# A change to a kernel

A Trainium2 kernel in raw Bass. Each change is traced through the code before it is run; then its result is given, and at the end why.

## The inputs

From the reference program:

~~~python
D_MODEL = 1024
BATCH = 1
SEQ = 2048
DEPTH = 1
CHUNK = 64
D_MIX = D_MODEL
HEAD_DIM = 64
NORM_EPS = 1e-6
RWKV_WIDTH = D_MIX // 2
RWKV_HEADS = RWKV_WIDTH // HEAD_DIM
DECAY_LORA = 32
ICLR_LORA = 32
GATE_LORA = 96
RWKV_COLS = 3 * RWKV_WIDTH + DECAY_LORA + ICLR_LORA + GATE_LORA
GN_EPS = 64e-5
ATT_WIDTH = D_MIX - RWKV_WIDTH
ATT_Q_HEADS = ATT_WIDTH // HEAD_DIM
ATT_KV_HEADS = 2
ATT_GROUP = ATT_Q_HEADS // ATT_KV_HEADS
WINDOW = 128
WINDOW_CHUNKS = WINDOW // CHUNK
KEY_BAND = WINDOW_CHUNKS * CHUNK
ATT_COLS = (ATT_Q_HEADS + 2 * ATT_KV_HEADS) * HEAD_DIM
IN_COLS = RWKV_COLS + ATT_COLS
REL_BUCKETS = 32
REL_MAX_DIST = 128
NEG_INF = -1e30
N_GROUPS = 4
EXPERTS_PER_GROUP = 8
N_EXPERTS = N_GROUPS * EXPERTS_PER_GROUP
TOP_K = 2
D_EXPERT = D_MODEL // 2
ROW_BLOCK = 128
kernel_name = "hybrid_rwkv7_swa_sink_hmoe_block"
~~~

The reference program's inputs, by name, type and shape:

~~~text
x: float32 [1, 2048, 1024]
c: float32 [1, 1024]
ada_w: float32 [1, 1024, 6144]
ada_b: float32 [1, 6144]
norm1_g: float32 [1, 1024]
w_in: float32 [1, 1024, 2464]
rwkv_shift_mix: float32 [1, 1696]
rwkv_w0: float32 [1, 512]
rwkv_w2: float32 [1, 32, 512]
rwkv_a0: float32 [1, 512]
rwkv_a2: float32 [1, 32, 512]
rwkv_g2: float32 [1, 96, 512]
rwkv_k_k: float32 [1, 512]
rwkv_k_a: float32 [1, 512]
rwkv_r_k: float32 [1, 8, 64]
rwkv_ln_w: float32 [1, 512]
rwkv_ln_b: float32 [1, 512]
q_norm_g: float32 [1, 64]
k_norm_g: float32 [1, 64]
attn_sinks: float32 [1, 8]
rel_bias: float32 [32, 8]
w_out: float32 [1, 1024, 1024]
norm2_g: float32 [1, 1024]
router_grp_w: float32 [1, 1024, 4]
router_grp_b: float32 [1, 4]
router_exp_w: float32 [1, 1024, 32]
router_exp_b: float32 [1, 32]
exp_w1: float32 [1, 32, 1024, 512]
exp_w3: float32 [1, 32, 1024, 512]
exp_w2: float32 [1, 32, 512, 1024]
~~~

## The kernel

This version passes the check below. Parts that the changes do not touch are left out, as marked.

~~~python
from contextlib import ExitStack
import numpy as np
import concourse.bass as bass
from concourse import mybir
F32 = mybir.dt.float32
I32 = mybir.dt.int32
U32 = mybir.dt.uint32
ALU = mybir.AluOpType
ACT = mybir.ActivationFunctionType
AX = mybir.AxisListType
D = 1024
T = 2048
P = 128
NT = T // P
KD = D // P
CHUNK = 64
# ... lines 17 to 25 left out
QH, KVH = 8, 2
# ... lines 27 to 34 left out
REL_PITCH = 256
NG, EG, NE, FE = 4, 8, 32, 512
NR = NG + NE
LANES = 4
LR = P // LANES
# ... lines 40 to 46 stand in the diff
PIECE_LOADS = (NLOAD - NLOAD // 2, NLOAD // 2)
LEVELS = (1, 2, 4, 8, 16, 32)
ADA_PIECES = (0, 1, 2, 3, 4, 5, 6, 7, 8, 9, 10, 11)
MOD1 = 4
MOD_COLS = {0: ("b1", 0), 1: ("b1", 4), 2: ("s1", 0), 3: ("s1", 4), 6: ("b2", 0), 7: ("b2", 4), 8: ("s2", 0), 9: ("s2", 4)}
MOD_GATES = {4: ("gt1", 0), 5: ("gt1", 512), 10: ("gt2", 0), 11: ("gt2", 512)}
COLS = {}
# ... lines 54 to 58 left out
NCOLS = _at
# ... lines 60 to 72 left out
NCONST = _at
# ... lines 74 to 79 left out
NPK = _at
# ... lines 81 to 122 left out
        self.nc, self.ctx, self.sems = nc, ctx, {}
# ... lines 124 to 138 left out
        at = uses.index(use)
# ... lines 140 to 158 left out
class Arena:
    def __init__(self, tensor, at=0):
        self.tensor, self.at = tensor, at
    def take(self, width):
        a = self.tensor[:, self.at:self.at + width]
        self.at += width
        return a
def split(ap, a):
    return ap.rearrange("p (a b) -> p a b", a=a)
def per_channel(col, n):
    p, k = col.shape
    return col.unsqueeze(2).to_broadcast([p, k, n])
def setup(nc, S, ps, V, ins, dram):
# ... lines 172 to 174 left out
    with nc.Block() as block:
        @block.sync
        def _(sp):
# ... lines 178 to 188 left out
        def _(act):
# ... lines 190 to 206 left out
        def _(pe):
# ... lines 208 to 224 left out
        def _(pool):
# ... lines 226 to 235 left out
        def _(dve):
# ... lines 237 to 259 left out
    for kk in range(KD // LANES):
# ... lines 261 to 267 left out
        mm = pe.matmul(out[:, 4 * i:4 * i + 4], rows[:, P * i:P * i + P], every32[:, 0:4], start=True, stop=True)
    return mm
def add_cols(dve, V, n, sums):
    name, at = MOD_COLS[n]
    lo = COLS["ada_b"][0] + 4 * ADA_PIECES[n]
# ... lines 273 to 275 left out
    for _ in range(n):
# ... lines 277 to 279 left out
def pass1(nc, S, ps, V, W, ins, dram, nt):
    B = Banks(S, "a", USES1, nt, ahead=("xT", "r", "k", "v", "lora", "q", "kv"))
    bank = {b: ps[i] for b, i in BANK1.items()}
    k, col, row, pk = V["k"], V["col"], V["row"], V["pk"]
    ident = k("ident")
# ... lines 285 to 303 left out
    with nc.Block() as block:
# ... lines 305 to 311 left out
            def store(t, b):
                S.wait(sp, "ya", t + 1)
                sp.sem_inc(S["passed"], 1)
                B.wait_read(sp, "T0", "tokK", t)
                sp.dma_start(dram["mid"][bass.ds(t, 1)].rearrange("a p n -> (a p) n"), V["pk_all"]).then_inc(S["stored"], 16)
                if isinstance(t, int) and t == nt - 2:
                    B.wait_full(sp, "A0", "q", nt - 1)
                    sp.wait_ge(S["stored"], 16 * (nt - 1))
                    for n in range(2):
                        load_pack(sp, S, W, dram, n, n)
                    sp.dma_start(W["w_router"], ins["w_router"].rearrange("(k p) n -> p k n", p=P)).then_inc(S["w_out"], 16)
                    sp.dma_start(W["gt1"], ins["gate_b"][:, 0:D].to_broadcast([P, D])).then_inc(S["gate_b"], 16)
# ... lines 324 to 470 left out
        def _(act):
# ... lines 472 to 524 left out
            def ew1(t, b):
                S.wait(act, "ew3", t)
                for name, use, out, bias in (("C0", "zw", "sw", "w0"), ("C1", "za", "sa", "a0")):
                    B.wait_full(act, name, use, t)
                    for c in range(CC):
                        a = act.activation(V[out][:, P * c:P * c + P], bank[name][:, P * c:P * c + P], ACT.Sigmoid,
                                           bias=col(bias)[:, c:c + 1])
# ... lines 532 to 553 left out
            def att3(g):
                def go(t, b):
                    S.wait(act, "negm", 2 * t + g + 1)
                    B.wait_full(act, "T1", "P1" if g == 0 else "P0", t - 1 + g)
                    for i in range(4):
                        h = 4 * g + i
                        act.activation(V["Pm_v"][:, i, :], V["L"][:, i, :], ACT.Exp,
                                       bias=V["negm"][:, h:h + 1], accum_out=V["sm"][:, h:h + 1])
# ... lines 562 to 577 left out
        def _(pool):
# ... lines 579 to 607 left out
        def _(dve):
# ... lines 609 to 646 left out
            def kk(t, b):
                fk = V["f"][b][:, CC:2 * CC, :]
                dve.tensor_tensor(split(V["kk"], CC), fk, per_channel(V["nk_k"], P), ALU.mult).then_inc(S["kkr"], 1)
# ... lines 650 to 670 left out
                dve.tensor_tensor(q4(AR[:, :, 0, :]), V["kk"].rearrange("p (c q n) -> p c q n", c=CC, q=2),
                                  Pb[:, :, 0:64].rearrange("p (c q) n -> p c q n", q=2), ALU.mult)
# ... lines 673 to 716 left out
            def att5(t, b):
# ... lines 718 to 723 left out
                dve.tensor_tensor(split(pk["ya"], QH), split(bank["C2"][:, :], QH), per_channel(V["den"], HD), ALU.mult).then_inc(S["ya"], 1)
            run(dve, {"norm": norm, "ev_r": ev("r"), "ev_k": ev("k"), "ev_v": ev("v"), "ev_lora": ev("lora"),
# ... lines 726 to 739 stand in the diff
    V["row"] = lambda n: V["rows"][:, ROWS[n][0]:ROWS[n][1]]
    for name in ("s1", "b1"):
        V[name] = a.take(KD)
    V["omka"], V["nk_k"] = a.take(CC), a.take(CC)
# ... lines 744 to 757 left out
        V[name] = a.take(w)
# ... lines 759 to 763 left out
        V[name] = a.take(w)
# ... lines 765 to 769 left out
        V[name] = a.take(w)
# ... lines 771 to 781 left out
        V[name] = s.take(w)
# ... lines 783 to 793 left out
def views2(V, arena, total):
    a = Arena(arena, V["base_end"])
    for name, w in (("w_out", KD * D), ("w_router", KD * NR), ("gt1", D), ("pk0", NPK), ("pk1", NPK), ("MT", 4 * CHUNK * H),
                    ("XX", 2 * C), ("Z", C), *((f"ET{l}", C) for l in _LV), ("G", C), ("U0", C),
                    ("WT", C), ("U", C), ("Stmp", C // 2), ("mu", 8), ("var", 8), ("rsy", 8), ("yc", C), ("sqy", C),
# ... lines 799 to 805 stand in the diff
            for hot in ("oh0", "oh1", "ohs"):
                V["2" + hot] = a.take(NT * NE)
        if name == "ET1":
            V["2yT_last"] = arena[:, a.at:a.at + D]
# ... lines 810 to 815 stand in the diff
        W[n] = split(W[n], H)
    W["XX"] = W["XX"].rearrange("p (g o n) -> p g o n", g=2, o=2)
# ... lines 818 to 826 left out
        W[n] = W[n].bitcast(U32)
    return W
def pass2(nc, S, ps, V, W, ins, dram, nt):
    B = Banks(S, "b", USES2, nt, ahead=sum((USES2[b] for b in ("Z0", "Z1", "X0", "X1", "YE")), ()),
              not_last={"O0": ("yT", "o"), "O1": ("yT", "o")})
    bank = {b: ps[i] for b, i in BANK2.items()}
    k, row = V["k"], V["row"]
    ident, level = k("ident"), split(k("level"), len(LEVELS))
    MT, XX, Z, ET = W["MT"], W["XX"], W["Z"], W["ET"]
    X, XT = (lambda rows, h: XX[rows, h // 4, 0, CHUNK * (h % 4):CHUNK * (h % 4) + CHUNK],
# ... lines 837 to 842 left out
    MODS = len(ADA_PIECES) - MOD1
# ... lines 844 to 862 left out
        def tile(t, parity, lo=-1, hi=2, upto=None):
# ... lines 864 to 870 left out
        tile(0, 0, lo=0)
# ... lines 872 to 879 left out
    with nc.Block() as block:
        @block.sync
        def _(sp):
            def load(n, b):
# ... lines 884 to 886 left out
            def residual(t, b):
                S.wait(sp, "x1_out", 16 * t)
                S.wait(sp, "xn2", t)
                sp.dma_start(W["x1"], dram["x"][bass.ds(t * P, P), :]).then_inc(S["xres"], 16)
            def residual_last(t, b):
                B.wait_full(sp, "O0", "yT", t - 1)
                sp.dma_start(x1_of(t), dram["x"][t * P:t * P + P, :]).then_inc(S["xres_last"], 16)
            def store_x1(t, b):
                S.wait(sp, "x1", t + 1)
                sp.dma_start(dram["x1"][bass.ds(t * P, P), :], x1_of(t)).then_inc(S["x1_out"], 16)
            def store_xn2(t, b):
                S.wait(sp, "xn2", t + 1)
                sp.dma_start(dram["xn2"][bass.ds(t * P, P), :], W["xn2"]).then_inc(S["xn2_out"], 16)
            def mod(i):
# ... lines 901 to 909 stand in the diff
            sp.dma_start(W["w_out"], ins["w_out"].rearrange("(k p) n -> p k n", p=P)).then_inc(S["w_out"], 16)
# ... lines 911 to 917 stand in the diff
        def _(pe):
            def wait_pack(n, b):
                S.wait(pe, f"pack{b}", 16 * (n // 2) + 16 if isinstance(n, int) else 8 * (n - b) + 16)
            def M(g):
                def go(n, b):
# ... lines 923 to 926 left out
                    pe.sem_inc(S["passed"], 1)
# ... lines 928 to 940 left out
            def blocks(name, lhs, rhs, heads, at=0, first=True, last=True):
                if first:
                    pe.sem_inc(S["passed"], 1)
# ... lines 944 to 985 left out
                pe.sem_inc(S["passed"], 1)
# ... lines 987 to 1001 left out
                pe.sem_inc(S["passed"], 1)
# ... lines 1003 to 1008 left out
            def scan(q, part):
                rows = chunk[q]
# ... lines 1011 to 1018 left out
                    pe.sem_inc(S["passed"], 1)
# ... lines 1020 to 1038 left out
                    pe.sem_inc(S["passed"], 1)
# ... lines 1040 to 1048 left out
                        pe.sem_inc(S["passed"], 1)
# ... lines 1050 to 1148 left out
        def _(act):
# ... lines 1150 to 1183 left out
            def h2T(t, b):
# ... lines 1185 to 1187 left out
                for c in range(4):
                    a = act.activation(W["h2T"][:, c, :], bank["O0"][:, P * c:P * c + P], ACT.Identity,
                                       scale=V["s2"][:, c:c + 1], bias=V["b2"][:, c:c + 1])
# ... lines 1191 to 1206 left out
        def _(pool):
# ... lines 1208 to 1228 left out
                pool.tensor_tensor(W["rs2"], W["ms2"], V["minus_half"][:, 0:1], ALU.pow).then_inc(S["rs2"], 1)
# ... lines 1230 to 1234 left out
        def _(dve):
# ... lines 1236 to 1260 left out
            def scan(q):
                rows = slice(64 * q, 64 * q + 64)
# ... lines 1263 to 1307 left out
            def res(n0):
                def go(t, b):
                    cols = slice(512 * n0, 512 * n0 + 512)
                    if t == nt - 1:
                        dve.wait_ge(S["xres_last"], 16)
                        dve.wait_ge(S["last_out"], n0 + 1)
                        dve.tensor_tensor(W["tmp"][:, cols], bank[f"X{n0}"][:, :], W["gt1"][:, cols], ALU.mult)
                    else:
                        S.wait(dve, "xres", 16 * t + 16)
                        B.wait_full(dve, f"O{n0}", "o", t)
# ... lines 1318 to 1320 left out
                    if n0 == 1:
                        i.then_inc(S["x1"], 1)
                return go
            def h2T(t, b):
                B.wait_full(dve, "O1", "hT", t)
# ... lines 1326 to 1329 left out
            def ss2(t, b):
                S.wait(dve, "ss2", t + 1)
                dve.tensor_scalar(W["ms2"], W["ss2"], 1.0 / D, 1e-6, ALU.mult, ALU.add).then_inc(S["ms2"], 1)
            def norm2(t, b):
                S.wait(dve, "rs2", t + 1)
# ... lines 1335 to 1340 stand in the diff
                B.wait_full(dve, "O0", "rt", t)
                rl = bank["O0"][:, 256:256 + NR]
                dve.tensor_tensor(W["g8"][:, 0:NG], rl[:, 0:NG], rb[:, 0:NG], ALU.add)
# ... lines 1344 to 1366 left out
                dve.tensor_copy(V["idx"][:, bass.ds(2 * t, 2)], W["ei8"][:, 0:2])
# ... lines 1368 to 1378 left out
                dve.tensor_tensor(W["pre"][:, after], W["pre"][:, at], W["ohs"][:, at], ALU.add)
                dve.tensor_copy(V["top_w"][:, bass.ds(2 * t, 1)], W["w0_"])
                dve.tensor_tensor(V["top_w"][:, bass.ds(2 * t + 1, 1)], W["w0_"], W["de"], ALU.mult)
            def mod(i):
# ... lines 1383 to 1388 left out
                if i >= 1:
# ... lines 1390 to 1397 left out
                        add = dve.tensor_tensor(g, g, bank["O1"][:, :], ALU.add)
                    add.then_inc(S["mod_added"], 1)
                if i == MODS:
# ... lines 1401 to 1429 stand in the diff
    for name in ("row_tok", "row_y", "need", "load", "nblk"):
        W[name] = W[name].bitcast(I32)
    a = Arena(arena, V["base_end"])
    for name in ("oh0", "oh1", "ohs", "pre"):
        W[name] = V["2" + name]
# ... lines 1435 to 1437 left out
        W[name] = a.take(w)
    for name in ("cnt", "nbi", "eb"):
        W[name] = a.take(NE)
# ... lines 1441 to 1443 left out
        W[name] = W["hT"][:, 2 * NT * i:2 * NT * i + 2 * NT]
    for i, name in enumerate(("qf", "q2", "q3", "nq")):
        W[name] = W["hT"][:, 10 * NT + i:10 * NT + i + 1]
    W["pstart"] = W["hT"][:, 10 * NT + 4:10 * NT + 4 + NE]
    for name in ("qi", "qend", "jq", "seg_at", "seg_end", "live", "start", "key", "apart", "at0",
                 "wait0"):
        W[name] = a.take(1)
    W["an"], W["less"] = a.take(2), a.take(3)
# ... lines 1452 to 1472 stand in the diff
    FH = FE // 2
    with nc.Block() as block:
        @block.sync
        def _(sp):
            for r in range(2):
                sp.sem_inc(S[f"piece{r}"], 16)
            sp.wait_ge(S["tables"], 1)
            nblk = sp.value_load(W["nblk"][0:1, 0:1], min_val=1, max_val=NB)
            def load(u, r):
                src = sp.value_load(W["load"][0:1, bass.ds(2 * u + r, 1)], min_val=0, max_val=NE * PIECES - 1)
                dst = sp.value_load(W["load"][0:1, bass.ds(2 * u + (NLOAD + r), 1)], min_val=0, max_val=DUMP + PIECE)
                free = sp.value_load(W["load"][0:1, bass.ds(2 * u + (2 * NLOAD + r), 1)], min_val=1,
                                     max_val=PIECES * NB + 1)
                sp.wait_ge(S[f"piece{r}"], 16 * u + 16)
                sp.wait_ge(S["phases"], free)
                sp.sem_inc(S["passed"], 1)
                sp.dma_start(W["slots"][:, bass.ds(dst, PIECE)],
                             ins["wex"][bass.ds(src, 1)].rearrange("a p n -> (a p) n"),
                             cond=free < nblk * PIECES + 1).then_inc(S[f"piece{r}"], 16)
            with sp.Fori(0, NLOAD // 2) as u:
                for r in range(2):
                    load(u, r)
            load(NLOAD // 2, 0)
# ... lines 1496 to 1520 stand in the diff
            pe.matmul(ps[1][:, 0:NE], k("ones"), W["pre"][:, NT * NE:], start=True, stop=True)
            pe.matmul(ps[1][0:NE, NE:NE + 1], W["pre"][:, NT * NE:], k("ones")[:, 0:1], start=True, stop=True).then_inc(S["rank"], 1)
            pe.matmul(ps[0][:, :], k("before"), W["ohs"], start=True, stop=False)
            pe.matmul(ps[0][:, :], k("ones"), W["pre"][:, 0:NT * NE], start=False, stop=True).then_inc(S["rank"], 1)
# ... lines 1525 to 1529 left out
            pe.matmul(ps[3][0:1, 0:NB], k("ones")[:, 0:1], W["up_to"], start=True, stop=True).then_inc(S["summed_up"], 1)
            idle_products(pe, ps[7], ident, 3)
            pe.wait_ge(S["asked"], 3)
            for i in range(3):
                for p in range(PIECES):
                    mm = pe.matmul(ps[4][0:1, NLOAD * i:NLOAD * i + NLOAD], W["val"][:, PIECES * i + p:PIECES * i + p + 1],
                                   W["hot"][:, NLOAD * p:NLOAD * p + NLOAD], start=(p == 0), stop=(p == PIECES - 1))
            mm.then_inc(S["summed_up"], 1)
            pe.sem_inc(S["phases"], 1)
            idle_products(pe, ps[7], ident, 8)
# ... lines 1540 to 1628 stand in the diff
                dve.drain()
            dve.engine_nop().then_inc(S["pre"], 1)
            dve.tensor_copy(W["part"], k("cand")[:, 2:3])
            dve.tensor_copy(W["iota"], k("iota_l"))
# ... lines 1633 to 1655 left out
            dve.tensor_copy(W["nblk"], W["qf"])
# ... lines 1657 to 1696 left out
            do(dve.tensor_copy(W["at"][0:1, 1:], ps[3][0:1, 0:NB]))
# ... lines 1698 to 1710 left out
            need = W["needf"][0:1, :].rearrange("o (p r b) -> o p r b", p=PIECES, r=2)
# ... lines 1712 to 1718 left out
            dve.tensor_scalar(W["need"][0:1, :], W["needf"][0:1, :], 16.0, 16.0, ALU.mult, ALU.add)
# ... lines 1720 to 1723 left out
            dve.tensor_copy(W["load"][0:1, 0:NLOAD], ps[4][0:1, 0:NLOAD])
            dve.tensor_copy(W["load"][0:1, 2 * NLOAD:], after)
            dve.drain()
            do(dve.scalar_tensor_tensor(W["spare"][0:1, :], after, W["wait0"][0:1, 0:1], W["odd"][0:1, 0:NLOAD], ALU.is_ge,
                                        ALU.mult))
            dve.tensor_tensor(W["load"][0:1, NLOAD:2 * NLOAD], to, W["spare"][0:1, :], ALU.add).then_inc(S["tables"], 1)
# ... lines 1730 to 1739 left out
            dve.tensor_scalar(W["lo"], W["desti"], LR - 1, None, ALU.bitwise_and)
            do(dve.tensor_scalar(W["hi"], W["desti"], 5, None, ALU.arith_shift_right))
            dve.tensor_copy(W["lof"], W["lo"])
            do(dve.tensor_copy(W["hif"], W["hi"]))
# ... lines 1744 to 1746 left out
            dve.scalar_tensor_tensor(W["hif"], W["lane"], W["nq"][:, 0:1], W["hif"], ALU.mult, ALU.add)
            do(dve.scalar_tensor_tensor(W["lof"], W["lane"], float(LR), W["lof"], ALU.mult, ALU.add))
            dve.tensor_tensor(W["tok_t"], W["tok_t"], W["lof"], ALU.subtract)
            for u in range(2 * NT // COLS_PER_TURN):
                cols = slice(COLS_PER_TURN * u, COLS_PER_TURN * u + COLS_PER_TURN)
# ... lines 1752 to 1841 stand in the diff
        W = views2(V, arena, total)
        assert V["w_in_at"][0] <= V["base_end"] + KD * D and V["base_end"] + KD * (D + NR) + D + 2 * NPK <= V["w_in_at"][1]
        pass1(nc, S, ps, V, W, ins, dram, nt)
# ... lines 1845 to 1847 left out
        W = views3(V, arena, total)
        experts(nc, S, ps, V, W, ins, dram)
        combine(nc, S, V, W, dram)
def expert_pieces(w1, w3, w2):
    up = np.stack([w.reshape(NE, 2, KD // 2, P, 2, FE // 2) for w in (w1, w3)], 5)
    up = up.transpose(0, 1, 3, 2, 4, 5, 6).reshape(NE, 2, P, PIECE)
    down = w2.reshape(NE, 1, FE // P, P, D).transpose(0, 1, 3, 2, 4).reshape(NE, 1, P, PIECE)
# ... lines 1855 to 1860 left out
def host_arrays(inputs):
    a = {n: np.asarray(v) for n, v in inputs.items()}
    cols = np.zeros((P, NCOLS), np.float32)
    def col(name, v):
        v = v.reshape(-1)
        lo, hi = COLS[name]
# ... lines 1867 to 1873 left out
    rows = np.concatenate([a[n].reshape(-1) for n in ("rwkv_ln_w", "rwkv_ln_b", "q_norm_g", "k_norm_g", "attn_sinks",
                                                      "router_grp_b", "router_exp_b")])[None, :]
    b = a["ada_b"].reshape(6, D)
    consts, onehot = shape_constants()
# ... lines 1878 to 1881 left out
            "w_router": np.concatenate([a["router_grp_w"][0], a["router_exp_w"][0]], 1),
            "wex": expert_pieces(a["exp_w1"][0], a["exp_w3"][0], a["exp_w2"][0])}
# ... lines 1884 to 1890 stand in the diff
    program(nc, ins, out)
    result = run_bass_kernel_spmd(nc, [arrays], core_ids=[0])
    return result.results[0]["out"].reshape(1, T, D)
~~~

## The check

Each version is built for the chip and then run in the instruction-level simulator with its race detector on. The run must end, and the outputs must be finite and agree with the reference within bounds. A version can fail by a data race, a semaphore race, a deadlock, NaN or inf, wrong values, a read of memory that it has not written, or a refusal by the build. The simulator fills memory that was never written with NaN and refuses most reads of bytes that still belong to an earlier tile.

## Change 1, to the kernel above

~~~diff
--- before.py
+++ after.py
@@ -40,7 +40,7 @@
 NB = -(-((2 * T + NE * (LR - 1)) // LR) // LANES)
 FULL_BLOCKS = NB - NT
 assert FULL_BLOCKS > 0
-COLS_PER_TURN = 8
+COLS_PER_TURN = 4
 PIECES = 3
 PIECE = 4096
 NLOAD = PIECES * (NE + LANES - 1)
@@ -726,14 +726,14 @@
                       "att1": att1, "kk": kk, "ew2": ew2, "ew3": ew3, "tok1": tok("tokB"), "tok2": tok("tokV"),
                       "att3_0": att3(0), "att3_1": att3(1), "att4_0": att4(0), "att4_1": att4(1), "att5_1": att5})
 def views(nc, ctx):
-    total = 53200
-    arena = ctx.enter_context(nc.sbuf_tensor("arena", [P, total], F32))
-    V = {}
+    total = 53204
+    arena = ctx.enter_context(nc.sbuf_tensor("arena", [P, total + 2 * D], F32))
+    V = {"rows1": arena[:, total:total + D], "gt2": arena[:, total + D:]}
     a = Arena(arena)
-    for name, w in (("idx", 2 * NT), ("top_w", 2 * NT), ("s2", KD), ("b2", KD), ("consts", NCONST), ("cols", NCOLS),
+    for name, w in (("idx", 2 * NT), ("top_w", 2 * NT), ("res_w", 2 * NT), ("s2", KD), ("b2", KD), ("consts", NCONST), ("cols", NCOLS),
                     ("rows", NROWS)):
         V[name] = a.take(w)
-    V["keep_end"] = 4 * NT + 2 * KD + P
+    V["keep_end"] = 6 * NT + 2 * KD + P
     V["slots_end"] = V["keep_end"] + LANES * PIECES * PIECE
     V["k"] = lambda n: V["consts"][:, CONSTS[n][0]:CONSTS[n][1]]
     V["col"] = lambda n: V["cols"][:, COLS[n][0]:COLS[n][1]]
@@ -799,7 +799,7 @@
                     ("vb", C), ("yT", D), ("lr", P), ("tmp", D), ("x1", D), ("xn2", D), ("h2T", D), ("junk2", D), ("ss2", 1),
                     ("ms2", 1), ("rs2", 1), ("g8", 8), ("m8", 8), ("i8", 8), ("gid", 1), ("ngm", 1), ("ge", 4), ("gs", 1),
                     ("ex", NE), ("eq", NE), ("off", NE), ("e8", 8), ("ei8", 8), ("dd", 1), ("de", 1), ("w0_", 1),
-                    ("pre", (NT + 1) * NE), ("ada0", KD * 512), ("ada1", KD * 512), ("mod0", 512), ("mod1", 512), ("gt2", D)):
+                    ("pre", (NT + 1) * NE), ("ada0", KD * 512), ("ada1", KD * 512), ("mod0", 512), ("mod1", 512)):
         if name == "mod0":
             assert a.at <= V["slots_end"]
             a.at = V["slots_end"]
@@ -810,6 +810,7 @@
         V["2" + name] = a.take(w)
     assert a.at <= total, a.at
     W = {n[1:]: v for n, v in V.items() if n[0] == "2"}
+    W["gt2"] = V["gt2"]
     for n in ("w_out", "w_router", "yT", "yT_last", "h2T"):
         W[n] = split(W[n], KD)
     for n in ("MT", "Z", *(f"ET{l}" for l in _LV)):
@@ -901,9 +902,6 @@
                 if i + 2 < MODS:
                     sp.wait_ge(S["ada_used"], MOD1 + i + 1)
                     load_ada(sp, S, W["ada"], ins, MOD1 + i + 2)
-                if i == MODS:
-                    sp.wait_ge(S["mod_added"], MOD1 + MODS)
-                    sp.dma_start(dram["gates"], W["gt2"]).then_inc(S["gates_out"], 16)
             load_ada(sp, S, W["ada"], ins, MOD1)
             sp.wait_ge(S["stored"], 16 * nt)
             load_ada(sp, S, W["ada"], ins, MOD1 + 1)
@@ -911,7 +909,6 @@
             sp.dma_start(W["gt2"], ins["gate_b"][:, D:].to_broadcast([P, D])).then_inc(S["gate_b"], 16)
             run(sp, {**mods(mod), "load": load, "yT": residual, "yTa": residual_last, "res1": store_x1, "norm2": store_xn2})
             sp.wait_ge(S["zero_row"], 16)
-            sp.wait_ge(S["gates_out"], 16)
             sp.wait_ge(S["xn2_out"], 16 * nt)
             sp.wait_ge(S["x1_out"], 16 * nt)
         @block.tensor
@@ -1335,6 +1332,7 @@
                 S.wait(dve, "xn2_out", 16 * t)
                 B.wait_full(dve, "O1", "hT", t - 1)
                 dve.tensor_scalar(W["xn2"], x1_of(t), W["rs2"][:, 0:1], None, ALU.mult).then_inc(S["xn2"], 1)
+                dve.tensor_tensor(V["res_w"][:, bass.ds(2 * t, 1)], W["ms2"], W["rs2"], ALU.mult)
             def route(t, b):
                 rb = row("rb")
                 S.wait(dve, "de", t)
@@ -1401,29 +1399,32 @@
                     dve.drain()
                     dve.scalar_tensor_tensor(V["s2"], V["s2"], 1.0, V["col"]("n2g"), ALU.add, ALU.mult).then_inc(S["mod2"], 1)
             dve.memset(W["pre"][:, 0:NE], 0.0)
+            dve.memset(V["res_w"], 0.0)
             dve.wait_ge(S["g8_fill"], 1)
             run(dve, {**mods(mod), "Ma": M(0), "Mb": M(1), **{f"Z{l}": Zl(l) for l in _LV}, "Wi": Wstep, "S0a": scan(0),
                       "S1a": scan(1), "mean": mean, "var": var, "gn1": gn1, "gn2": gn2, "res0": res(0), "res1": res(1), "ss2": ss2,
                       "norm2": norm2, "h2": h2T, "turn_r": route, "pick": pick, "weigh": weigh})
 SLOT = PIECES * PIECE
-FLIGHT = 4
 DUMP = LANES * SLOT - 2 * PIECE
 def views3(V, arena, total):
     W = {}
     a = Arena(arena, V["keep_end"])
     W["slots"] = a.take(LANES * SLOT)
     for name, w in (("xT", D), ("h", FE), ("hT", FE), ("xg", D), ("tok_t", 2 * NT), ("lof", 2 * NT), ("hif", 2 * NT),
-                    ("row_tok", NB + 1), ("row_y", NB + 1), ("idx_now", 1), ("idx_y", 1), ("need", 2 * PIECES * NB), ("load", 3 * NLOAD), ("nblk", 1)):
+                    ("row_tok", NB + 2), ("row_y", NB + 2), ("idx_now", 1), ("idx_y", 1), ("w_now", 1), ("res_now", 1), ("need", 2 * PIECES * NB), ("load", 3 * NLOAD), ("nblk", 1)):
         W[name] = a.take(w)
     h_at = V["keep_end"] + LANES * SLOT + D
-    W["ysb"] = arena[:, h_at:h_at + D]
-    assert COLS_PER_TURN * (NB + 1) <= D // 2 and COLS_PER_TURN * P <= D
-    W["lo_hot"] = [split(w, COLS_PER_TURN) for w in (W["xT"], W["ysb"])]
-    W["hi_hot"] = [split(W["xg"][:, D // 2 * i:D // 2 * i + COLS_PER_TURN * (NB + 1)], COLS_PER_TURN) for i in range(2)]
-    W["tokf"] = W["xg"][:, D - NB - 1:]
-    W["part"] = W["xg"][:, D // 2 - P - 1:D // 2 - P]
-    assert COLS_PER_TURN * (NB + 1) + P <= D // 2
-    W["iota"] = W["xg"][:, D // 2 - P:D // 2]
+    tables_at = h_at + 2 * FE + D
+    W["gated"] = arena[:, h_at:h_at + D]
+    W["row_w"] = arena[:, tables_at:tables_at + NB]
+    W["row_res"] = arena[:, tables_at + NB:tables_at + 2 * NB]
+    W["ring"] = [W["xg"], V["rows1"], V["gt2"]]
+    W["gt2"] = V["gt2"]
+    HOTS = 3 * COLS_PER_TURN * NB
+    assert 2 * NB <= 6 * NT and 2 * HOTS <= D and 2 * COLS_PER_TURN * P <= D and P + NB + 3 <= D
+    W["lo_hot"] = [split(W["xT"][:, D // 2 * i:D // 2 * i + COLS_PER_TURN * P], COLS_PER_TURN) for i in range(2)]
+    W["hi_hot"] = [W["xg"][:, HOTS * i:HOTS * i + HOTS].rearrange("p (f c n) -> p f c n", f=3, c=COLS_PER_TURN) for i in range(2)]
+    W["iota"], W["tokf"], W["part"] = (V["rows1"][:, lo:hi] for lo, hi in ((0, P), (P, P + NB + 2), (P + NB + 2, P + NB + 3)))
     assert a.at <= total, a.at
     for name in ("idx_now", "idx_y"):
         W[name] = W[name].bitcast(U32)
@@ -1452,21 +1453,25 @@
     for name in ("nbi", "coli", "desti", "lo", "hi", "qi", "needi"):
         W[name] = W[name].bitcast(I32)
     assert a.at <= total, a.at
-    a = Arena(arena, V["keep_end"])
-    W["slot"] = [a.take(SLOT) for _ in range(LANES)]
-    per_slot = PIECE // D
-    W["x1"] = [W["slot"][t // per_slot][:, D * (t % per_slot):D * (t % per_slot) + D] for t in range(NT)]
-    W["flight"] = [W["slot"][i // 2][:, PIECE * (1 + i % 2):PIECE * (2 + i % 2)] for i in range(FLIGHT)]
-    W["gt2"] = W["slot"][FLIGHT // 2][:, PIECE:PIECE + D]
-    assert FLIGHT // 2 < LANES - 1 and SLOT * (LANES - 1) + PIECE <= DUMP
+    assert 2 * D * NT <= DUMP
+    W["pairs"] = arena[:, V["keep_end"]:V["keep_end"] + 2 * D * NT].rearrange("p (t n) -> p t n", t=NT)
     return W
+def by_threes(eng, nblk, step):
+    with eng.Fori(0, NB // 3) as u:
+        for i in range(3):
+            with eng.If(3 * u + i < nblk):
+                step(3 * u + i, i)
+    for b in range(NB // 3 * 3, NB):
+        with eng.If(nblk > b):
+            step(b, b % 3)
 def experts(nc, S, ps, V, W, ins, dram):
     k = V["k"]
     te = lambda ap: ap.rearrange("p (t e) -> p t e", e=NE)
     ee = te
     idx = V["idx"].rearrange("p (t c) -> p t c", c=2)
     ident = k("ident")
-    bank = dict(zip(("HA", "HB", "HT", "X0", "X1", "Y0", "Y1"), ps))
+    bank = dict(zip(("HA", "HB", "HT", "X", "G0", "Y0", "G1", "Y1"), ps))
+    ring = W["ring"]
     xT, hT, h = split(W["xT"], KD), split(W["hT"], FE // P), W["h"]
     rows = [slice(LR * j, LR * j + LR) for j in range(LANES)]
     slot = [W["slots"][:, SLOT * j:SLOT * j + SLOT] for j in range(LANES)]
@@ -1496,25 +1501,34 @@
         @block.gpsimd
         def _(pool):
             pool.wait_ge(S["row_tok"], 1)
-            def gather(b):
+            def gather(b, n):
                 pool.tensor_copy(W["idx_now"].bitcast(I32), W["row_tok"][:, bass.ds(b, 1)])
                 pool.drain()
-                pool.indirect_dma_start(W["xg"], None, dram["xn2"],
+                pool.indirect_dma_start(ring[n % 3], None, dram["xn2"],
                                         bass.IndirectOffsetOnAxis(ap=W["idx_now"], axis=0)).then_inc(S["xg"], 16)
-            def scatter(b):
-                pool.wait_ge(S["y_read"], b + 1)
+            def scatter(b, n):
+                pool.wait_ge(S["y_done"], b + 2)
                 pool.tensor_copy(W["idx_y"].bitcast(I32), W["row_y"][:, bass.ds(b, 1)])
                 pool.drain()
-                pool.indirect_dma_start(dram["y"], bass.IndirectOffsetOnAxis(ap=W["idx_y"], axis=0), W["ysb"],
+                pool.indirect_dma_start(dram["y"], bass.IndirectOffsetOnAxis(ap=W["idx_y"], axis=0), ring[n % 3],
                                         None).then_inc(S["y_out"], 16)
             nblk = pool.value_load(W["nblk"][0:1, 0:1], min_val=1, max_val=NB)
-            gather(0)
-            with pool.Fori(0, NB) as b:
-                with pool.If(b < nblk):
-                    pool.wait_ge(S["x_turned"], b + 1)
-                    gather(b + 1)
-                    scatter(b)
-            scatter(nblk)
+            gather(0, 0)
+            pool.wait_ge(S["xg"], 16)
+            gather(1, 1)
+            pool.sem_inc(S["y_out"], 16)
+            pool.wait_ge(S["gt2_moved"], 1)
+            def rows_of(b, n):
+                pool.wait_ge(S["y_out"], b * 16 + 16)
+                pool.sem_inc(S["passed"], 1)
+                pool.wait_ge(S["xg"], b * 16 + 32)
+                gather(b + 2, n + 2)
+                scatter(b, n)
+            by_threes(pool, nblk, rows_of)
+            pool.wait_ge(S["y_out"], nblk * 16 + 16)
+            pool.sem_inc(S["passed"], 1)
+            pool.wait_ge(S["xg"], nblk * 16 + 32)
+            pool.sem_inc(S["passed"], 1)
         @block.tensor
         def _(pe):
             pe.wait_ge(S["pre"], 1)
@@ -1540,89 +1554,97 @@
             for u in range(2 * NT // COLS_PER_TURN):
                 pe.wait_ge(S["entries"], u + 1)
                 for i in range(COLS_PER_TURN):
-                    mm = pe.matmul(ps[5][:, 0:NB + 1], W["lo_hot"][u % 2][:, i, :], W["hi_hot"][u % 2][:, i, :],
+                    mm = pe.matmul(split(ps[5][:, 0:3 * NB], 3), W["lo_hot"][u % 2][:, i, :], W["hi_hot"][u % 2][:, :, i, :],
                                    start=(u == i == 0), stop=(u == 2 * NT // COLS_PER_TURN - 1 and i == COLS_PER_TURN - 1))
                 mm.then_inc(S["placed"], 1)
             pe.wait_ge(S["tables"], 1)
             idle_products(pe, ps[7], ident, 16)
-            def turn_x(b):
-                pe.wait_ge(S["xg"], 16 * b + 16)
-                for g in range(2):
-                    for i in range(4):
-                        c = 4 * g + i
-                        mm = pe.transpose(bank[f"X{g}"][:, P * i:P * i + P], W["xg"][:, P * c:P * c + P], ident)
+            def turn_x(b, n, g):
+                if g == 0:
+                    pe.wait_ge(S["xg"], 16 * b + 16)
+                else:
+                    pe.wait_ge(S["xT"], 2 * b + 1)
+                for i in range(4):
+                    c = 4 * g + i
+                    mm = pe.transpose(bank["X"][:, P * i:P * i + P], ring[n % 3][:, P * c:P * c + P], ident)
                 mm.then_inc(S["x_turned"], 1)
             nblk = pe.value_load(W["nblk"][0:1, 0:1], min_val=1, max_val=NB)
-            turn_x(0)
-            with pe.Fori(0, NB) as b:
-                with pe.If(b < nblk):
-                    def weights(p):
-                        for r in range(2):
-                            need = pe.value_load(W["need"][0:1, bass.ds(b + (2 * p + r) * NB, 1)], min_val=16,
-                                                 max_val=16 * PIECE_LOADS[r] + 16)
-                            pe.wait_ge(S[f"piece{r}"], need)
-                    def up(p, g, ks):
-                        for kk in ks:
-                            at = PIECE * p + D * (kk % (KD // 2)) + 2 * FH * g
-                            for j in range(LANES):
-                                mm = pe.matmul(bank[("HA", "HB")[g]][rows[j], :], xT[:, kk, rows[j]],
-                                               slot[j][:, at:at + 2 * FH], start=(kk == 0), stop=(kk == KD - 1))
-                        return mm
-                    def turn_h(g):
-                        pe.wait_ge(S["h"], 2 * b + g + 1)
-                        for c in (2 * g, 2 * g + 1):
-                            mm = pe.transpose(bank["HT"][:, P * c:P * c + P], h[:, P * c:P * c + P], ident)
-                        mm.then_inc(S["h_turned"], 1)
-                    def down(g, n0):
-                        for c in (2 * g, 2 * g + 1):
-                            for j in range(LANES):
-                                at = 2 * PIECE + D * c + 512 * n0
-                                mm = pe.matmul(bank[f"Y{n0}"][rows[j], :], hT[:, c, rows[j]], slot[j][:, at:at + 512],
-                                               start=(c == 0), stop=(c == 3))
-                        return mm
-                    pe.wait_ge(S["xT"], b + 1)
-                    weights(0)
-                    up(0, 0, range(0, 4))
-                    up(0, 1, range(0, 4)).then_inc(S["phases"], 1)
-                    weights(1)
-                    up(1, 0, range(4, 8)).then_inc(S["up"], 1)
-                    up(1, 1, range(4, 8)).then_inc(S["phases"], 1)
-                    turn_h(0)
-                    turn_x(b + 1)
-                    weights(2)
-                    pe.wait_ge(S["hT"], 2 * b + 1)
-                    pe.wait_ge(S["y_read"], b + 1)
-                    down(0, 0)
-                    turn_h(1)
-                    down(0, 1)
-                    pe.wait_ge(S["hT"], 2 * b + 2)
-                    down(1, 0)
-                    down(1, 1).then_inc(S["phases"], 1)
+            def block_of(b, n):
+                def weights(p):
+                    for r in range(2):
+                        need = pe.value_load(W["need"][0:1, bass.ds(b + (2 * p + r) * NB, 1)], min_val=16,
+                                             max_val=16 * PIECE_LOADS[r] + 16)
+                        pe.wait_ge(S[f"piece{r}"], need)
+                def up(p, g, ks):
+                    for kk in ks:
+                        at = PIECE * p + D * (kk % (KD // 2)) + 2 * FH * g
+                        for j in range(LANES):
+                            mm = pe.matmul(bank[("HA", "HB")[g]][rows[j], :], xT[:, kk, rows[j]],
+                                           slot[j][:, at:at + 2 * FH], start=(kk == 0), stop=(kk == KD - 1))
+                    return mm
+                def turn_h(g):
+                    pe.wait_ge(S["h"], 2 * b + g + 1)
+                    for c in (2 * g, 2 * g + 1):
+                        mm = pe.transpose(bank["HT"][:, P * c:P * c + P], h[:, P * c:P * c + P], ident)
+                    mm.then_inc(S["h_turned"], 1)
+                def down(g, n0):
+                    for c in (2 * g, 2 * g + 1):
+                        for j in range(LANES):
+                            at = 2 * PIECE + D * c + 512 * n0
+                            mm = pe.matmul(bank[f"Y{n0}"][rows[j], :], hT[:, c, rows[j]], slot[j][:, at:at + 512],
+                                           start=(c == 0), stop=(c == 3))
+                    return mm
+                pe.wait_ge(S["xT"], 2 * b + 1)
+                pe.sem_inc(S["passed"], 1)
+                weights(0)
+                up(0, 0, range(0, 4))
+                up(0, 1, range(0, 4)).then_inc(S["phases"], 1)
+                pe.wait_ge(S["xT"], 2 * b + 2)
+                pe.sem_inc(S["passed"], 1)
+                weights(1)
+                up(1, 0, range(4, 8)).then_inc(S["up"], 1)
+                up(1, 1, range(4, 8)).then_inc(S["phases"], 1)
+                turn_h(0)
+                turn_x(b + 1, n + 1, 0)
+                weights(2)
+                pe.wait_ge(S["hT"], 2 * b + 1)
+                pe.wait_ge(S["y_read"], b + 1)
+                down(0, 0)
+                turn_h(1)
+                down(0, 1)
+                turn_x(b + 1, n + 1, 1)
+                pe.wait_ge(S["hT"], 2 * b + 2)
+                down(1, 0)
+                down(1, 1).then_inc(S["phases"], 1)
+            turn_x(0, 0, 0)
+            turn_x(0, 0, 1)
+            by_threes(pe, nblk, block_of)
         @block.scalar
         def _(act):
-            def turned_x(b):
-                act.wait_ge(S["x_turned"], b + 1)
-                for c in range(KD):
-                    a = act.activation(xT[:, c, :], bank[f"X{c // 4}"][:, P * (c % 4):P * (c % 4) + P], ACT.Identity,
+            def turned_x(b, g):
+                act.wait_ge(S["x_turned"], 2 * b + g + 1)
+                for i in range(4):
+                    c = 4 * g + i
+                    a = act.activation(xT[:, c, :], bank["X"][:, P * i:P * i + P], ACT.Identity,
                                        scale=V["s2"][:, c:c + 1], bias=V["b2"][:, c:c + 1])
                 a.then_inc(S["xT"], 1)
             act.wait_ge(S["tables"], 1)
             nblk = act.value_load(W["nblk"][0:1, 0:1], min_val=1, max_val=NB)
-            turned_x(0)
+            act.activation(bank["G0"][:, :], W["gt2"][:, 0:512], ACT.Copy)
+            act.activation(bank["G1"][:, :], W["gt2"][:, 512:], ACT.Copy).then_inc(S["gt2_moved"], 1)
+            turned_x(0, 0)
+            turned_x(0, 1)
             with act.Fori(0, NB) as b:
                 with act.If(b < nblk):
                     for g, name in enumerate(("HA", "HB")):
                         if g == 0:
                             act.wait_ge(S["up"], b + 1)
-                            act.wait_ge(S["y_out"], b * 16 + 16)
+                            act.wait_ge(S["y_done"], b + 1)
                         else:
                             act.wait_ge(S["phases"], b * PIECES + 3)
                         act.activation(h[:, FH * g:FH * g + FH], bank[name][:, 0:FH], ACT.Sigmoid).then_inc(S["sg"], 1)
-                    turned_x(b + 1)
-            for t in range(NT):
-                act.dma_start(W["x1"][t], dram["x1"][P * t:P * t + P, :]).then_inc(S[f"x1_in{t // FLIGHT}"], 16)
-            act.wait_ge(S["y_out"], nblk * 16 + 16)
-            act.sem_inc(S["passed"], 1)
+                    turned_x(b + 1, 0)
+                    turned_x(b + 1, 1)
         @block.vector
         def _(dve):
             def do(ins):
@@ -1752,90 +1774,84 @@
                 lo, hi = W["lo_hot"][u % 2], W["hi_hot"][u % 2]
                 if u >= 2:
                     dve.wait_ge(S["placed"], u - 1)
-                dve.tensor_tensor(hi, W["iota"][:, 0:NB + 1].unsqueeze(1).to_broadcast([P, COLS_PER_TURN, NB + 1]),
-                                  per_channel(W["hif"][:, cols], NB + 1), ALU.is_equal)
+                dve.tensor_tensor(hi[:, 0], W["iota"][:, 0:NB].unsqueeze(1).to_broadcast([P, COLS_PER_TURN, NB]),
+                                  per_channel(W["hif"][:, cols], NB), ALU.is_equal)
                 dve.tensor_tensor(lo, W["iota"].unsqueeze(1).to_broadcast([P, COLS_PER_TURN, P]),
                                   per_channel(W["lof"][:, cols], P), ALU.is_equal)
                 dve.drain()
-                dve.tensor_tensor(hi, hi, per_channel(W["tok_t"][:, cols], NB + 1), ALU.mult).then_inc(S["entries"], 1)
+                dve.tensor_tensor(hi[:, 1], hi[:, 0], per_channel(V["top_w"][:, cols], NB), ALU.mult)
+                dve.tensor_tensor(hi[:, 2], hi[:, 0], per_channel(V["res_w"][:, cols], NB), ALU.mult)
+                dve.drain()
+                dve.tensor_tensor(hi[:, 0], hi[:, 0], per_channel(W["tok_t"][:, cols], NB), ALU.mult).then_inc(S["entries"], 1)
             dve.wait_ge(S["placed"], 2 * NT // COLS_PER_TURN)
-            do(dve.tensor_scalar(W["tokf"], ps[5][:, 0:NB + 1], float(2 * T), W["part"], ALU.add, ALU.add))
-            dve.tensor_copy(W["row_y"][:, 1:], W["tokf"][:, 0:NB])
-            do(dve.tensor_copy(W["row_y"][:, 0:1], W["tokf"][:, NB:]))
+            dve.memset(W["tokf"][:, NB:], float(2 * T))
+            do(dve.tensor_scalar(W["tokf"][:, 0:NB], ps[5][:, 0:NB], float(2 * T), W["part"], ALU.add, ALU.add))
+            do(dve.tensor_copy(W["row_y"], W["tokf"]))
             do(dve.tensor_scalar(W["tokf"], W["tokf"], float(2 * T), None, ALU.min))
             do(dve.tensor_copy(W["row_tok"], W["tokf"]))
             dve.tensor_scalar(W["row_tok"], W["row_tok"], 1, None, ALU.arith_shift_right).then_inc(S["row_tok"], 1)
+            dve.tensor_copy(W["row_w"], ps[5][:, NB:2 * NB])
+            dve.tensor_copy(W["row_res"], ps[5][:, 2 * NB:3 * NB])
             nblk = dve.value_load(W["nblk"][0:1, 0:1], min_val=1, max_val=NB)
             dve.sem_inc(S["y_read"], 1)
-            with dve.Fori(0, NB) as b:
-                with dve.If(b < nblk):
-                    for g, name in enumerate(("HA", "HB")):
-                        cols = slice(FH * g, FH * g + FH)
-                        dve.wait_ge(S["sg"], 2 * b + g + 1)
-                        dve.tensor_tensor(h[:, cols], h[:, cols], bank[name][:, 0:FH], ALU.mult)
-                        dve.drain()
-                        dve.tensor_tensor(h[:, cols], h[:, cols], bank[name][:, FH:], ALU.mult).then_inc(S["h"], 1)
-                        dve.wait_ge(S["h_turned"], 2 * b + g + 1)
-                        dve.tensor_copy(hT[:, 2 * g:2 * g + 2, :],
-                                        split(bank["HT"][:, 256 * g:256 * g + 256], 2)).then_inc(S["hT"], 1)
-                    dve.wait_ge(S["phases"], b * PIECES + PIECES + 1)
-                    for n0 in range(2):
-                        i = dve.tensor_copy(W["ysb"][:, 512 * n0:512 * n0 + 512], bank[f"Y{n0}"][:, :])
-                    i.then_inc(S["y_read"], 1)
+            dve.sem_inc(S["y_done"], 1)
+            dve.wait_ge(S["gt2_moved"], 1)
+            def block_of(b, i):
+                dve.tensor_copy(W["w_now"], W["row_w"][:, bass.ds(b, 1)])
+                dve.tensor_copy(W["res_now"], W["row_res"][:, bass.ds(b, 1)])
+                dve.drain()
+                for g, name in enumerate(("HA", "HB")):
+                    cols = slice(FH * g, FH * g + FH)
+                    dve.wait_ge(S["sg"], 2 * b + g + 1)
+                    do(dve.tensor_tensor(h[:, cols], h[:, cols], bank[name][:, 0:FH], ALU.mult))
+                    dve.scalar_tensor_tensor(h[:, cols], h[:, cols], W["w_now"][:, 0:1], bank[name][:, FH:], ALU.mult,
+                                             ALU.mult).then_inc(S["h"], 1)
+                    dve.wait_ge(S["h_turned"], 2 * b + g + 1)
+                    dve.tensor_copy(hT[:, 2 * g:2 * g + 2, :],
+                                    split(bank["HT"][:, 256 * g:256 * g + 256], 2)).then_inc(S["hT"], 1)
+                dve.wait_ge(S["phases"], b * PIECES + PIECES + 1)
+                halves = [slice(512 * n0, 512 * n0 + 512) for n0 in range(2)]
+                for n0, cols in enumerate(halves):
+                    down = dve.tensor_copy(W["gated"][:, cols], bank[f"Y{n0}"][:, :])
+                down.then_inc(S["y_read"], 1)
+                dve.drain()
+                for n0, cols in enumerate(halves):
+                    dve.tensor_tensor(W["gated"][:, cols], W["gated"][:, cols], bank[f"G{n0}"][:, :], ALU.mult)
+                dve.drain()
+                for cols in halves:
+                    row = dve.scalar_tensor_tensor(ring[i][:, cols], ring[i][:, cols], W["res_now"][:, 0:1],
+                                                   W["gated"][:, cols], ALU.mult, ALU.add)
+                row.then_inc(S["y_done"], 1)
+            by_threes(dve, nblk, block_of)
 def combine(nc, S, V, W, dram):
-    buf = [{n: w[:, D * i:D * i + D] for i, n in enumerate(("y0", "y1", "sum", "res"))} for w in W["flight"]]
-    tiles = [(t, t % FLIGHT, t // FLIGHT) for t in range(NT)]
+    pairs = W["pairs"]
     with nc.Block() as block:
         @block.sync
         def _(sp):
-            sp.dma_start(W["gt2"], dram["gates"]).then_inc(S["gt2"], 16)
-            for t, b, u in tiles:
-                if u:
-                    sp.wait_ge(S["summed"], t - FLIGHT + 1)
-                sp.dma_start(W["flight"][b][:, 0:2 * D], dram["y"][2 * P * t:2 * P * t + 2 * P, :].rearrange(
-                    "(p c) n -> p (c n)", c=2)).then_inc(S[f"y_in{b}"], 16)
-            sp.wait_ge(S["gt2"], 16)
+            for g in range(NT // 2):
+                sp.dma_start(pairs[:, 2 * g:2 * g + 2, :], dram["y"][4 * P * g:4 * P * g + 4 * P, :].rearrange(
+                    "(a p c) n -> p a (c n)", a=2, c=2)).then_inc(S[f"y_in{g}"], 16)
             for r in range(2):
                 sp.wait_ge(S[f"piece{r}"], 16 * PIECE_LOADS[r] + 16)
         @block.vector
         def _(dve):
-            dve.wait_ge(S["gt2"], 16)
-            for t, b, u in tiles:
-                m = buf[b]
-                dve.wait_ge(S["scaled"], t + 1)
-                dve.scalar_tensor_tensor(m["sum"], m["y1"], V["top_w"][:, 2 * t + 1:2 * t + 2], m["sum"], ALU.mult, ALU.add)
-                dve.drain()
-                dve.tensor_tensor(m["sum"], m["sum"], W["gt2"], ALU.mult)
-                dve.drain()
-                dve.wait_ge(S[f"x1_in{u}"], 16 * FLIGHT)
-                if u:
-                    dve.wait_ge(S[f"stored_out{b}"], 16 * u)
-                dve.tensor_tensor(m["res"], m["sum"], W["x1"][t], ALU.add).then_inc(S["summed"], 1)
+            for t in range(NT):
+                if t % 2 == 0:
+                    dve.wait_ge(S[f"y_in{t // 2}"], 16)
+                dve.tensor_tensor(pairs[:, t, 0:D], pairs[:, t, 0:D], pairs[:, t, D:], ALU.add).then_inc(S["summed"], 1)
         @block.scalar
         def _(act):
-            def scale(t, b, u):
-                act.wait_ge(S[f"y_in{b}"], 16 * u + 16)
-                if u:
-                    act.wait_ge(S["summed"], t - FLIGHT + 1)
-                act.activation(buf[b]["sum"], buf[b]["y0"], ACT.Copy, scale=V["top_w"][:, 2 * t:2 * t + 1]
-                               ).then_inc(S["scaled"], 1)
-            def store(t, b, u):
+            for t in range(NT):
                 act.wait_ge(S["summed"], t + 1)
-                act.dma_start(dram["out"][P * t:P * t + P, :], buf[b]["res"]).then_inc(S[f"stored_out{b}"], 16)
-            scale(*tiles[0])
-            for i, tile in enumerate(tiles):
-                if i + 1 < NT:
-                    scale(*tiles[i + 1])
-                store(*tile)
-            for b in range(FLIGHT):
-                act.wait_ge(S[f"stored_out{b}"], 4 * NT)
+                act.dma_start(dram["out"][P * t:P * t + P, :], pairs[:, t, 0:D]).then_inc(S["stored_out"], 16)
+            act.wait_ge(S["stored_out"], 16 * NT)
 def program(nc, ins, out, nt=NT, stages=9):
     with ExitStack() as ctx:
         S = Sync(nc, ctx)
         ps = [ctx.enter_context(nc.psum_tensor(f"ps{i}", [P, 512], F32)) for i in range(8)]
         V, arena, total = views(nc, ctx)
         scratch = lambda n, shape, dt=F32: nc.dram_tensor(n, shape, dt, kind="Internal").ap()
-        dram = {"x": ins["x"], "gates": scratch("gates", [P, D]), "bias": scratch("bias", [QH, CHUNK * (REL_PITCH + 1)]), "mid": scratch("mid", [NT, P, NPK]),
+        dram = {"x": ins["x"], "bias": scratch("bias", [QH, CHUNK * (REL_PITCH + 1)]), "mid": scratch("mid", [NT, P, NPK]),
                 "x1": scratch("x1", [T, D]), "xn2": scratch("xn2", [T + 1, D]),
                 "y": scratch("y", [2 * T + P, D]), "out": out}
         setup(nc, S, ps, V, ins, dram)
@@ -1884,7 +1900,7 @@
 def kernel(**inputs):
     import concourse.bacc as bacc
     from concourse.bass_utils import run_bass_kernel_spmd
-    nc = bacc.Bacc("TRN2", target_bir_lowering=False, num_devices=1)
+    nc = bacc.Bacc("TRN2", target_bir_lowering=False, num_devices=1, dynamic_dma_scratch_size=8192)
     arrays = {n: np.ascontiguousarray(v) for n, v in host_arrays(inputs).items()}
     ins = {n: nc.dram_tensor(n, v.shape, mybir.dt.from_np(v.dtype), kind="ExternalInput").ap() for n, v in arrays.items()}
     out = nc.dram_tensor("out", (T, D), F32, kind="ExternalOutput").ap()
~~~

### Trace

1. Hunks in order.
- `COLS_PER_TURN` 8 to 4.
- `views`: arena `total + 2 * D` wide, with `rows1` and `gt2` at its top; new `res_w`; `keep_end` grows by 32.
- `views2`: `gt2` taken from `V`.
- pass2 sync: the `gates` store and `gates_out` wait go.
- `norm2`: new write of `res_w`; memset of `res_w`.
- `views3`: `gated`, `row_w`, `row_res`, `ring`, `w_now`, `res_now`, `pairs`; `iota`, `tokf`, `part` move to `rows1`.
- `by_threes`; banks renamed: X=ps3, G0=ps4, Y0=ps5, G1=ps6, Y1=ps7.
- Pool: three-buffer ring, new waits on `xg`, `y_out`, `y_done`, `gt2_moved`.
- PE: table matmul with 3 fields; `turn_x` in halves through one bank.
- ScalarE: copies `gt2` into G0/G1; waits `y_done`.
- VectorE: weight and residual tables; gating per block.
- `combine`: pair sum only. `dynamic_dma_scratch_size=8192`.

2. Constants. LR=32, NB=ceil(((4096+992)//32)/4)=ceil(159/4)=40. HOTS=3·4·40=480; 960≤1024, 80≤96, 171≤1024: the asserts hold. `2*D*NT`=32768 ≤ DUMP=40960. `by_threes` runs 13 trips of 3, then b=39 with n=0.

3. Space. Arena: (53204+2048)·4=221,008 B. The Trainium skill, "SBUF — State Buffer", gives 224 KiB=229,376 B; less 8,192 B scratch leaves 221,184 B, at most 176 B spare. `views3`: old sum 208+49152+3072+96+82+2+240+315+1=53,168 ≤53,200 (NLOAD=105). New: +32, +2, +2 =53,204, equal to `total`. It fits exactly. Other SBUF allocations, if any, lie in lines left out.

4. Does `res_w` read `rs2` in order? `S.wait(dve, "rs2", t + 1)` precedes it in `norm2`. ms2·rs2 = ms2^0.5, and xn2·that = x1, so the residual lands on column 2t only; odd columns keep the memset 0. The sum of a pair then holds x1 once, and `top_w` enters through `w_now`, `gt2` through G0/G1. The algebra matches the old combine.

5. Can the next write of `rs2` overtake the new read? The read stands after the instruction carrying `.then_inc(S["xn2"], 1)` and has no increment. Pool's write for t+1 needs `ms2` t+2, incremented by a later VectorE instruction `ss2(t+1)`, provided Pool waits on `ms2`; that wait is in lines left out. The rewrite of `ms2` is later on the same FIFO queue, after its wait on `ss2`.

6. Bank G0 is ps[4], which also holds the load table. VectorE reads `ps[4][0:1, 0:NLOAD]` before the instruction with `.then_inc(S["tables"], 1)`. ScalarE does `act.wait_ge(S["tables"], 1)` before writing G0. That wait closes it. G1=ps[6] has no printed earlier user in this block. VectorE reads G after `dve.wait_ge(S["gt2_moved"], 1)`. ScalarE may write fp32 to PSUM, and the multiply has one PSUM input.

7. Y0=ps[5] holds the tables read by `dve.tensor_copy(W["row_w"], ps[5]...)` and `row_res`. These follow the `row_tok` increment, and only `dve.sem_inc(S["y_read"], 1)` comes after them. The Trainium skill, "PSUM — Partial Sum Buffer", warns that a sequencer increment is not a completion signal, so `y_read` gives no order. PE's `down(0, 0)` also waits `S["hT"] ≥ 2b+1`, attached to a later VectorE copy, after a `dve.drain()` at the head of `block_of`. That orders the overwrite. The same drain precedes reuse; the read of `row_w` into `w_now` follows its write by `row_res` copy, `value_load` and waits, with no drain between: `row_res` is written, then `w_now` is copied, then `row_res` is read. One intervening op stands between each write and read, which the Trainium skill, "VectorE: DVE Perf Modes", names as enough.

8. `row_w`, `row_res` overlay 80 words at `tables_at`: `tok_t` (32), `lof` (32), half of `hif`. Their last VectorE reads precede the final `entries` increment, and `dve.wait_ge(S["placed"], 8)` lies between. Safe.

9. First gathers. `gather(0, 0)` writes `xg`, holder of `hi_hot`; `row_tok` is incremented after `placed`=8, so PE is done. `gather(1, 1)` writes `rows1`, holder of `tokf`, `iota`, `part`; the last read of `tokf` is before the `row_tok` increment. `idx_now` is rewritten only after `wait_ge(S["xg"], 16)`. `gather(2)` writes `gt2` after `gt2_moved`. ScalarE's `turned_x(0, 0)` writes `xT` over `lo_hot` via `x_turned`, `xg`, `row_tok`.

10. Ring by hand. b=0: `y_out`≥16 (the `sem_inc`), `xg`≥32; gather(2)→ring[2]; scatter(0) waits `y_done`≥2 (1 initial + block 0), reads ring[0]. b=1: `y_out`≥32, so scatter(0) has landed; gather(3)→ring[0]. b=20, n=2: `y_out`≥336, gather(22)→ring[4%3=1], freed by scatter(19). One gather and one scatter at most are in flight on each semaphore when a wait is taken. Last b=39: `row_tok[:, 41]` is inside NB+2=42; columns 40, 41 hold 4096→2048, the zero row. `row_y` dump rows 4096+part stay below 2T+P if `part` is under 128; `cand` is in lines left out.

11. Does `xg` race? PE waits 16b+16 for gather(b); gather(b+1) is issued only after Pool itself saw `xg` ≥16(b+1). So only gather(b) can reach that value. Final waits: `y_out` nblk·16+16, `xg` nblk·16+32 with nblk+2 gathers. Counts agree.

12. VectorE overwrites ring[i] in place at block b. PE's reads `turn_x(b, ·, 1)` occurred in block b−1, before `phases` 3b+4, which VectorE waits on. Gather(b) landed before PE's `xg` wait. Both orders are transitive.

13. Bank X. `turn_x(b+1, n+1, 0)` writes X; ScalarE's last read is `turned_x(b, 1)`, `xT`=2b+2, waited earlier in `block_of`. `turn_x(b+1, ·, 1)` waits `xT`≥2b+3, given by `turned_x(b+1, 0)`. Prologue: g=1 waits `xT`≥1. ScalarE's write of `xT` chunks follows `x_turned`, issued after all `up` matmuls of block b, which complete in program order.

14. Deadlock? Block 0: PE up, `phases` 2, 3; ScalarE sigmoid g0 needs `y_done`≥1 (initial), g1 `phases`≥3; PE `turn_x(1,1,0)` needs `xg`≥32. `turn_h(1)` needs `h`=2, from VectorE after `hT`=1; then `turn_x(1,1,1)` needs ScalarE's `turned_x(1,0)`, which needs `x_turned`=3, already given. `gather(b+2)` at Pool needs scatter(b−1), needing `y_done` b+1; PE needs it in block b+1. No cycle.

15. `gated` overlays `h` and `hT`. Its write waits `phases`≥3b+4, after `down(1, 1)`. The next sigmoid into `h` waits `y_done`≥b+1; VectorE's `hT` write for b+1 follows `sg`. Y banks: `y_read`≥b+1 guards the next `down`. The shape `split(ps[5][:, 0:120], 3)` against a strided [128,3,40] moving operand matches.

16. `combine` loads 32768 words into the slot region while the `piece` waits come only at the end of its sync stream. Late loads carry `cond=free < nblk * PIECES + 1`; taken loads whose data PE needed have landed through `weights`. Loads directed to DUMP write from offset 40960, above `pairs`. Whether `dst` of unneeded loads is always DUMP rests on table lines left out. `stored_out` is waited only at its full 256.

17. No printed line shows a certain fault. The riskiest new accesses are the in-place ring writes, closed by `pool.wait_ge(S["y_out"], b * 16 + 16)` and `y_done`, and the Y0 overwrite, closed by the `hT` wait. Possible but unshown: the 176 B margin, the drain-free table copies, a halved descriptor scratch. The forecast is a pass.

Verdict before the run: it passes the check (chance of passing: 60 in 100).

### Result

The version failed with a data race.

~~~text
RaceCondition: Single-core race (core 0)
READ(arena) without proper synchronization with prior op WRITE(arena) which is DVE instruction #2295, but this READ is only synchronized with DVE instructions through #2293.
Prior Instruction I-22734 : DVE TensorCopy out=[dt.float32@arena_set+52464:[[55252, 128], [1, 40]]] in=[dt.float32@ps5_set+40:[[512, 128], [1, 40]]] 
Current Instruction I-22757 : DVE TensorCopy out=[dt.float32@arena_set+52646:[[55252, 128], [1, 1]]] in=[dt.float32@arena_set:R[DVE_tmp_22762][[55252, 128], [1, 1]]] 
~~~

## Trying a fix

The current instruction reads the arena into column 52646, which is `w_now`: `xg` ends at 52464, then come 96 words of `tok_t`, `lof` and `hif`, twice 42, and two index words. The prior write, VectorE #2295, fills 40 columns at 52464 from `ps5`+40: the new `row_w`. VectorE is synchronized with itself only through #2293, before the `row_tok` shift, the `row_w` copy and the `row_res` copy. No drain follows; the first in `block_of` comes after both reads. Step 7 wrongly took one intervening instruction as enough. The repair must complete both table writes before `w_now` and `res_now` are copied. One drain at the head of `block_of` does this, and also separates the last read of `res_now` from its rewrite in the next block.

~~~diff
--- before.py
+++ after.py
@@ -1798,4 +1798,5 @@
             dve.wait_ge(S["gt2_moved"], 1)
             def block_of(b, i):
+                dve.drain()
                 dve.tensor_copy(W["w_now"], W["row_w"][:, bass.ds(b, 1)])
                 dve.tensor_copy(W["res_now"], W["row_res"][:, bass.ds(b, 1)])
~~~

Each call of `block_of` now starts with VectorE idle, so `row_w` and `row_res` are complete before the register-indexed reads. The drain waits on no other engine, changes no semaphore count and takes no memory, so it adds no cycle. What remains is a second fault in the parts not yet reached: the ring of three buffers, the reuse of `ps[5]`, or the pair loads of `combine` over the slots. Recounting their waits shows no gap, which favours a pass. Chance of passing: 77 in 100.

The patched version stopped with an error in the simulator.

~~~text
RuntimeError: Attempt to update semaphore #224 s_y_out in software dma but it must start at 0 and instead its value is 16
~~~

### A second try, on top of the first

The race on `row_w` is gone, and a second fault that it hid now shows. The message names `s_y_out`: a software DMA must find its semaphore at 0 at first use, and here it finds 16. The change set this off with `pool.sem_inc(S["y_out"], 16)`, which stands before any scatter. The first DMA to increment `y_out` is `scatter(0)`, issued on the Pool queue after it. The Trainium skill, "DMA: Bandwidth & Descriptors", states the same rule. The preset only made the wait of block 0 pass, so the repair drops it and lowers both `y_out` waits by 16. Block b then waits for exactly the b scatters already issued, and the end for `nblk`. `xg` has no preset; the `piece` presets belong to loads issued from the sync engine.

~~~diff
--- before.py
+++ after.py
@@ -1517,8 +1517,7 @@
             pool.wait_ge(S["xg"], 16)
             gather(1, 1)
-            pool.sem_inc(S["y_out"], 16)
             pool.wait_ge(S["gt2_moved"], 1)
             def rows_of(b, n):
-                pool.wait_ge(S["y_out"], b * 16 + 16)
+                pool.wait_ge(S["y_out"], b * 16)
                 pool.sem_inc(S["passed"], 1)
                 pool.wait_ge(S["xg"], b * 16 + 32)
@@ -1526,5 +1525,5 @@
                 scatter(b, n)
             by_threes(pool, nblk, rows_of)
-            pool.wait_ge(S["y_out"], nblk * 16 + 16)
+            pool.wait_ge(S["y_out"], nblk * 16)
             pool.sem_inc(S["passed"], 1)
             pool.wait_ge(S["xg"], nblk * 16 + 32)
~~~

At b=0 the wait asks for 0 and passes; at b=1 it asks for 16, after `scatter(0)` has landed, so `gather(3)` may refill ring 0. The order of the ring is as before and `y_out` starts at 0. A register-held wait for 0 is new, but a wait for at least 0 holds at once. Left open are the later blocks, the smaller descriptor scratch and `combine`, none of which has run to its end. Chance of passing: 74 in 100.

The patched version passed the check.

The run confirms that the drain and the `y_out` counts starting from 0 pass the check; the patched version was not run on a chip. The patch cures the preset and gives up no wait on a scatter. One drain before the loop would not separate the last read of `res_now` from its rewrite in the next block; that variant was not run. "The preset only made the wait of block 0 pass" is false: each block's `b * 16 + 16` and the final wait counted it.

## Why change 1 failed

The race detector orders a VectorE read only after the VectorE writes it is synchronized with; queue position does not count. The rule comes from the message. Before the change the block loop read no per-row table on VectorE, so no such pair existed.

The detector is stricter than the Trainium skill, "VectorE: DVE Perf Modes", which measured that one intervening VectorE instruction removes the stale read. The `row_res` copy and then the `w_now` copy stand between these pairs, so a chip likely would not show it.

The second rule: a semaphore must stand at 0 when its first software DMA uses it. The old kernel had no preset: its first scatter wrote to the rows that `W["row_y"][:, 0:1]` names, and that DMA supplied the first 16 for `act.wait_ge(S["y_out"], b * 16 + 16)`. The change dropped that extra scatter and put `sem_inc` in its place.

The trace in hindsight. Step 7 reached the pair and closed it wrongly, assuming that the race detector accepts a remedy measured on the chip. The page it cites adds that AWS's compiler treats a same-engine read-after-write as needing a semaphore, and the step skipped that warning.

The printed code showed the convention: the two `tensor_scalar` writes of `tokf` and the `row_y` and `row_tok` copies just above are wrapped in `do`, while the two new table copies are bare. Step 7 also places the drain "at the head of `block_of`", though it follows the `w_now` and `res_now` copies, and it names only the `sem_inc` on `y_read` after the table copies, where one on `y_done` follows too.

Step 10 accepted "`y_out`≥16 (the `sem_inc`)" and checked only the counts. It did not ask whether a semaphore of a Pool DMA may be preset. The `piece` presets look alike, but those loads are issued from the sync engine.

Step 17's "No printed line shows a certain fault" is false: it filed "the drain-free table copies" under "Possible but unshown", though those lines and the preset are all printed. Its other two doubts there, the 176 B margin and the halved descriptor scratch, did not stop the patched version. Step 15 is off by one in its counts: after block b the next sigmoid waits for `y_done` at b+2, and the next `down` for `y_read` at b+2; the orders it names still hold. The sums of steps 2 and 3 recount correctly.

To carry over. In raw Bass, when a change adds a VectorE write to SBUF that a later VectorE instruction reads, look for an explicit drain or a wait on an increment attached to the writer or a later VectorE instruction, directly or through another engine that waited on it, between the two. An intervening instruction, a `sem_inc` or a wait on another engine's unrelated work did not satisfy the race detector here. Check too that a semaphore incremented by a Pool DMA is still 0 at that DMA's first use, and count its waits from 0.
